# A change to a kernel

A Trainium2 kernel in raw Bass. Each change is traced through the code before it is run; then its result is given, and at the end why.

## The inputs

From the reference program:

~~~python
D_MODEL = 1024
BATCH = 1
SEQ = 256
DEPTH = 2
HEAD_DIM = 64
MIX_WIDTH = D_MODEL
GROUP_WIDTH = MIX_WIDTH // 2
N_HEADS = GROUP_WIDTH // HEAD_DIM
CONV_WIDTH = 31
MOBA_BLOCK = 256
MOBA_TOPK = 3
MOBA_Q_CHUNK = 32
NSA_KV_HEADS = 2
NSA_KV_WIDTH = NSA_KV_HEADS * HEAD_DIM
NSA_CMP_LEN = 32
NSA_CMP_STRIDE = 16
NSA_CMP_HIDDEN = 256
NSA_SEL_BLOCK = 64
NSA_TOPN = 16
NSA_WINDOW = 512
NSA_Q_CHUNK = 64
NSA_FORCE = 1e4
SWA_KV_HEADS = 2
SWA_KV_WIDTH = SWA_KV_HEADS * HEAD_DIM
SWA_WINDOW = 128
BAND_Q_BLOCK = 128
EPS = 1e-6
NEG = -1e30
TINY = 1e-30
EVEN_SIZES = (GROUP_WIDTH, GROUP_WIDTH, GROUP_WIDTH, GROUP_WIDTH, GROUP_WIDTH, GROUP_WIDTH, GROUP_WIDTH)
ODD_SIZES = (GROUP_WIDTH, NSA_KV_WIDTH, NSA_KV_WIDTH, NSA_KV_WIDTH, NSA_KV_WIDTH, NSA_KV_WIDTH,
             NSA_KV_WIDTH, 3 * N_HEADS, GROUP_WIDTH, GROUP_WIDTH, SWA_KV_WIDTH, SWA_KV_WIDTH, GROUP_WIDTH)
EVEN_IN = sum(EVEN_SIZES)
ODD_IN = sum(ODD_SIZES)
CHUNK = 64
MIX_WIDTH_2 = D_MODEL
D_FF = 2816
def setup_inputs(seed=0):
    out = dict(first_inputs(seed))
    for name, value in second_inputs(seed + 1).items():
        if name != "x":
            out[name + "_2"] = value
    return out
def setup_inputs(seed=0):
    import zlib
    import numpy as np
    out = dict(_drawn_inputs(seed))
    spreads = {}
    factors = {'norm_g': 2.797,
     'a_conv_b': 2.84,
     'a_ln_g': 5.279,
     'a_ln_b': 6.472,
     'b_qnorm_g': 8.0,
     'b_knorm_g': 8.0,
     'c_qnorm_g': 8.0,
     'c_knorm_cmp_g': 43.163,
     'c_knorm_slc_g': 8.0,
     'c_knorm_win_g': 8.0,
     'c_pos_k': 8.0,
     'c_pos_v': 43.056,
     'c_k_b1': 8.0,
     'c_k_b2': 35.782,
     'c_v_b1': 42.148,
     'c_v_b2': 25.993,
     'd_qnorm_g': 8.0,
     'd_knorm_g': 8.0,
     'd_sinks': 47.624,
     'a0_2': 20.44,
     'k_k_2': 200.0,
     'ln_x_b_2': 200.0,
     'ffn1_norm_2': 7.391,
     'mix_norm_2': 2.989,
     'w_lora_up_2': 8.0,
     'a_lora_up_2': 4.396,
     'k_a_2': 8.0,
     'r_k_2': 3.867,
     'ln_x_w_2': 45.834,
     'ffn2_norm_2': 7.537}
    for name, (base, spread) in spreads.items():
        noise = np.random.default_rng([zlib.crc32(name.encode()), seed]).standard_normal(out[name].shape)
        drawn = base * np.exp(spread * noise) if base else spread * noise
        out[name] = jnp.asarray(drawn.astype(out[name].dtype))
    for name, factor in factors.items():
        out[name] = (out[name] * factor).astype(out[name].dtype)
    return out
~~~

## The kernel

This version passes the check below. Parts that the changes do not touch are left out, as marked.

~~~python
from contextlib import ExitStack
import numpy as np
import concourse.bass as bass
from concourse import mybir
ALU = mybir.AluOpType
ACT = mybir.ActivationFunctionType
F32 = mybir.dt.float32
F32R = mybir.dt.float32r
AX_X = mybir.AxisListType.X
P = 128
T = 256
D = 1024
KT = D // P
NTT = T // P
DFF = 2816
FT = DFF // P
HD = 64
NH = 8
# ... lines 19 to 21 left out
CH = 64
NCH = T // CH
NSLOT = 6
SS = 2
RING = 3 * SS
# ... lines 27 to 35 left out
        self.at, self.n = {}, 0
    def add(self, name, width):
        self.at[name] = (self.n, width)
# ... lines 39 to 81 left out
    half = HD // 2
# ... lines 83 to 91 left out
        for jj in range(2):
# ... lines 93 to 97 left out
        for jj in range(2):
# ... lines 99 to 233 left out
SPLIT = {kind: split_plan(kind) for kind in ("even", "odd", "mix")}
# ... lines 235 to 246 left out
    return sum(len(SPLIT[p[0]][0]) for p in PHASES[:n] if p[0] in SPLIT)
# ... lines 248 to 262 left out
def build(nc, x_in, stream, params, csts, bias_in, lora_in, gains_in, vb2, sinks, out):
    ctx = ExitStack()
    with ctx:
        def sb(name, *shape):
            return ctx.enter_context(nc.sbuf_tensor(name, [P, *shape], F32))
        def flat(ap):
            return ap.rearrange("p a b -> p (a b)")
        names = {}
        def sem(name):
            if name not in names:
                names[name] = ctx.enter_context(nc.semaphore(name))
            return names[name]
        PS = ctx.enter_context(nc.psum_tensor("PS", [P, 8, 512], F32))
        Wr = sb("weight_ring", NSLOT, KT, P)
        X = sb("x_res", NTT, D)
        YT = sb("yT", KT, T)
# ... lines 279 to 289 left out
        def cst(name, lo=0, n=None):
            o, w = CST.at[name]
            return CSTt[:, o + lo:o + (w if n is None else lo + n)]
        ident = cst("ident")
# ... lines 294 to 301 left out
        PROJ_END = 2 * (RING * D + KT * T)
        SPLIT_END = PROJ_END + 2 * SS * T
        place = [0]
        def at(*shape):
            n = int(np.prod(shape))
            o = place[0]
            place[0] = o + n
            assert o + n <= ARENA, o + n
            a = arena[:, o:o + n]
            if len(shape) == 1:
                return a
            letters = "abcdef"[:len(shape)]
            return a.rearrange(f"p ({' '.join(letters)}) -> p {' '.join(letters)}",
                               **{c: s for c, s in zip(letters, shape)})
# ... lines 316 to 319 left out
        place[0] = PROJ_END
        ZA = at(4, T)
# ... lines 322 to 325 left out
        S = at(3, 2, SPAN)
# ... lines 327 to 333 left out
        ZB = at(4, T)
# ... lines 335 to 351 left out
        place[0] = shared_end
        Q2 = at(4, T)
        KSW = at(2, T)
        KD = at(T)
        X2 = at(2, 2, T)
# ... lines 357 to 384 stand in the diff
        gS = at(4, T)
        kkr = at(4, T)
        csum = at(4, T)
        em = at(4, T)
        en = at(4, T)
        ep = at(4, T)
        qR, kR = at(2, T), at(2, T)
        Vret = at(NTT, 512)
# ... lines 393 to 401 stand in the diff
            return slice(q * CH, (q + 1) * CH)
        def later_columns(a, s):
            return a.rearrange("p m (b two i) -> p m b two i", two=2, i=s)[:, :, :, 1, :]
        AU = [flat(a).rearrange("p (a n) -> p a n", a=2) for a in (em, csum)]
        Mt = flat(en).rearrange("p (c j n) -> p c j n", c=2, n=P)
        aw = AW.rearrange("p a b c d -> p (a b c d)")
        Sst3 = aw[:, 0:3 * 4 * P].rearrange("p (c j n) -> p c j n", c=3, j=4)
        EM = aw[:, 3 * 4 * P:4 * 4 * P].rearrange("p (j n) -> p j n", j=4)
        RpT = rS
        Yl = kh
        def bc(ap, n):
            return ap.unsqueeze(2).broadcast_to([ap.shape[0], ap.shape[1], n])
        def rep(ap, n):
            return ap.unsqueeze(1).broadcast_to([ap.shape[0], n, ap.shape[1]])
        def banks(a, n=2):
            return PS[:, a:a + n, :].rearrange("p a b -> p (a b)")
        def chunks_of(a, g):
            return banks(a).rearrange("p (q m t) -> p m q t", q=2, t=CH)[:, 4 * g:4 * g + 4]
        def bank2(a, w):
            return banks(a).rearrange("p (a b) -> p a b", b=w)
# ... lines 422 to 430 left out
            def wait(self, n):
                self.eng.wait_ge(self.sem, n)
# ... lines 433 to 506 left out
        def _(pe):
# ... lines 508 to 534 left out
                    pe.wait_ge(sem("job_out"), jb0 + n)
                elif n >= 4:
                    pe.wait_ge(sem("job_out"), jb0 + n - 3)
# ... lines 538 to 561 left out
                ins.then_inc(sem("job_made"), 1)
# ... lines 563 to 640 left out
                pe.wait_ge(sem("job_out"), jb0 + 14)
# ... lines 642 to 699 left out
                pe.wait_ge(sem("job_out"), jb0 + 5)
# ... lines 701 to 706 left out
                    pe.wait_ge(sem("job_out"), jb0 + 7)
# ... lines 708 to 747 left out
                        pe.wait_ge(sem("job_out"), jb0 + 10)
# ... lines 749 to 756 left out
                        pe.wait_ge(sem("job_out"), jb0 + 11)
# ... lines 758 to 774 left out
                pe.wait_ge(sem("job_out"), jb0 + 14)
# ... lines 776 to 825 left out
            def mixer(l, tile0, jb0, n):
                J = lambda i: job("mix", tile0, jb0, i)
# ... lines 828 to 849 left out
                for j in range(2):
# ... lines 851 to 865 stand in the diff
                        for j in range(4):
# ... lines 867 to 900 stand in the diff
                    for j in range(2):
                        for c2 in range(NTT):
# ... lines 903 to 905 left out
                            for q in range(2):
                                c = 2 * c2 + q
                                if c:
# ... lines 909 to 933 stand in the diff
                            o = j * CH
                            for q in range(2):
                                tokens = slice(g * P + q * CH, g * P + (q + 1) * CH)
                                for e in range(2):
                                    rows = slice(e * HD, (e + 1) * HD)
# ... lines 939 to 955 stand in the diff
                        pe.wait_ge(sem("xi_made"), 2 * l * (INV_STEPS + 1) + 2 * s + g + 1)
                        later = later_columns(XI[:, g], 2 << s)
# ... lines 958 to 969 left out
                    for g in range(2):
# ... lines 971 to 973 left out
                        for m in range(4):
                            for q in range(2):
                                for a in range(2):
                                    ins = pe.matmul(PS[half(q), 4 + 2 * g + a, m * P:m * P + CH // 2],
# ... lines 978 to 999 stand in the diff
                        o = PS[:, b, j * P:(j + 1) * P]
                        pe.matmul(o, Btok[half(q), g, j * P:(j + 1) * P], AU[g][half(q), 1, j * P:(j + 1) * P],
                                  start=(j == 0), stop=False, skip_group_check=True)
                        ins = pe.matmul(o, Ktok[half(q), g, j * P:(j + 1) * P], Vtok[half(q), g, j * P:(j + 1) * P],
                                        start=False, stop=last, skip_group_check=True)
                    return ins
                def carried(c, b):
                    for j in range(4):
# ... lines 1008 to 1048 stand in the diff
                for j in range(2):
# ... lines 1050 to 1055 stand in the diff
                            ins = pe.matmul(PS[:, 6 + j, :], cst("blk"), flat(sw[:, 2 * j:2 * j + 2, :]),
                                            start=True, stop=True)
# ... lines 1058 to 1060 left out
                out_projection("mix", tile0, n, y_wait)
# ... lines 1062 to 1072 left out
        def _(act):
# ... lines 1074 to 1076 left out
            def rstd(n):
                act.preload_act_table_set("natural_log_exp_and_others")
                for t in range(NTT):
                    if n:
                        act.wait_ge(sem("x_made"), 4 * (n - 1) + 2 * t + 2)
                    elif t == 0:
                        act.wait_ge(sem("x_loaded"), 16 * NTT)
# ... lines 1084 to 1096 left out
            def split_to(count):
                tiles, last, _ = SPLIT[now["kind"]]
                for q in range(now["done"], count):
                    tile = now["tile0"] + tiles[q]
                    act.wait_ge(*loaded(tile))
                    if q >= RING:
                        act.wait_ge(sem("job_made"), now["jb0"] + last[tiles[q - RING]] + 1)
                    act.activation(Wh[:, q % RING], Wr[:, tile % NSLOT], ACT.Copy).then_inc(sem("tile_hi"), 1)
                now["done"] = max(now["done"], count)
# ... lines 1106 to 1116 left out
            def job_made(jb0, n):
                split_to(SPLIT[now["kind"]][2][n])
                act.wait_ge(sem("job_made"), jb0 + n + 1)
                return PS[:, job_bank(now["kind"], n), :]
# ... lines 1121 to 1123 left out
                act.activation(dst, ps[:, 0:width], ACT.Copy).then_inc(sem("job_out"), 1)
# ... lines 1125 to 1152 left out
            def even_layer(jb0, hn0):
                for n in range(2):
                    act.activation(flat(ugate[:, 2 * n:2 * n + 2, :]), job_made(jb0, n), ACT.Sigmoid)\
                       .then_inc(sem("job_out"), 1)
                for n in range(2, 4):
                    act.activation(flat(conv[:, 2 * n - 4:2 * n - 2, :]), job_made(jb0, n), ACT.Copy)\
                       .then_inc(sem("job_out"), 1)
                for n in range(4, 8):
                    dst = Q1 if n < 6 else K1
# ... lines 1162 to 1164 left out
                    act.activation(V[:, n - 8, :], job_made(jb0, n), ACT.Copy).then_inc(sem("job_out"), 1)
                act.preload_act_table_set("natural_log_exp_and_others")
                headnorms("even", hn0, [(i, 4 + i) for i in range(4)])
                for n in range(10, 14):
                    dst = ZB if n < 12 else ZA
                    j = 2 * (n % 2)
                    act.activation(flat(dst[:, j:j + 2, :]), job_made(jb0, n), ACT.Silu).then_inc(sem("job_out"), 1)
# ... lines 1172 to 1187 left out
                    act.activation(X2[HD:P, n, :, 0:T - 1], ps[HD:P, :, 1:T], ACT.Copy).then_inc(sem("job_out"), 1)
# ... lines 1189 to 1193 left out
                    act.activation(flat(dst[:, j:j + 2, :]), job_made(jb0, n), ACT.Copy).then_inc(sem("job_out"), 1)
# ... lines 1195 to 1209 left out
                    act.activation(gates[:, n - 5, :], ps[:, SPAN:SPAN + 24], ACT.Copy).then_inc(sem("job_out"), 1)
# ... lines 1211 to 1220 left out
                act.wait_ge(sem("job_out"), jb0 + 7)
# ... lines 1222 to 1242 left out
                        act.wait_ge(sem("job_out"), jb0 + 12)
# ... lines 1244 to 1249 left out
                        act.wait_ge(sem("job_out"), jb0 + 14)
# ... lines 1251 to 1284 left out
            def ffn(tile0, f0, n):
                split_gu(tile0, f0, 1)
                split_down(tile0, f0, 0)
                def step(i, it=None):
                    s = i % SS
                    act.wait_ge(sem("gu_made"), turns(it, FLOOP, f0 + i + 1))
                    act.activation(sg[:, s, :], PS[:, 4 + s, 0:T], ACT.Silu).then_inc(sem("silu_made"), 1)
                    act.wait_ge(sem("act_made"), turns(it, FLOOP, f0 + i + 1))
                    act.activation(Ah[:, s, :], aT[:, s, :], ACT.Copy).then_inc(sem("act_hi"), 1)
# ... lines 1294 to 1306 left out
            def mixer(l, jb0):
                act.wait_ge(sem("const_loaded"), CONSTS)
                def raw_copy(n):
# ... lines 1310 to 1312 left out
                    act.activation(raw[:, n % 2, :, 1:T + 1], ps, ACT.Copy).then_inc(sem("job_out"), 1)
# ... lines 1314 to 1333 left out
                act.activation(flat(gS), banks(4), ACT.Copy).then_inc(sem("g_copied"), 1)
                act.wait_ge(sem("kkr_made"), l + 1)
                act.activation(flat(kksq), flat(kkr), ACT.Square).then_inc(sem("kksq_made"), 1)
# ... lines 1337 to 1339 left out
                act.preload_act_table_set("natural_log_exp_and_others")
                act.wait_ge(sem("csum_made"), l + 1)
# ... lines 1342 to 1359 stand in the diff
                        if dst is None:
                            ins = act.activation(heads_first(c2), PS[:, b + c2, :].rearrange("p (h n) -> p h n", n=HD),
                                                 ACT.Copy)
# ... lines 1363 to 1370 stand in the diff
                    act.activation(flat(Osq[:, 2 * e:2 * e + 2, :]), PS[:, e, :], ACT.Square)
                    ins = act.activation(flat(Oret[:, 2 * e:2 * e + 2, :]), PS[:, e, :], ACT.Copy)
                ins.then_inc(sem("osq_made"), 1)
                act.wait_ge(sem("oss_made"), l + 1)
# ... lines 1375 to 1397 stand in the diff
                inv_root(flat(aS), banks(6), 1.0 / HD, cst("lneps")).then_inc(sem("gn_rs_made"), 1)
            for n, (kind, l, tile0, jb0, f0, hn0) in enumerate(PHASES):
# ... lines 1400 to 1415 left out
        def _(dve):
# ... lines 1417 to 1438 left out
            def split_to(count):
                tiles, last, _ = SPLIT[now["kind"]]
                for q in range(now["done"], count):
                    tile = now["tile0"] + tiles[q]
                    dve.wait_ge(sem("tile_hi"), now["before"] + q + 1)
                    dve.tensor_tensor(Wl[:, q % RING], Wr[:, tile % NSLOT], Wh[:, q % RING], ALU.subtract)\
                       .then_inc(sem("tile_lo"), 1)
                now["done"] = max(now["done"], count)
# ... lines 1447 to 1516 left out
                dve.wait_ge(sem("job_out"), jb0 + 4)
# ... lines 1518 to 1540 left out
                dve.wait_ge(sem("job_out"), jb0 + 14)
# ... lines 1542 to 1556 left out
                    dve.wait_ge(sem("job_out"), jb0 + kv + 1)
# ... lines 1558 to 1673 left out
            def mixer(l, jb0):
# ... lines 1675 to 1677 left out
                def shift(n, dst):
                    split_for(n)
                    dve.wait_ge(sem("job_out"), jb0 + n + 1)
# ... lines 1681 to 1699 left out
                dve.tensor_tensor(flat(em), flat(csum), flat(sw), ALU.subtract).then_inc(sem("csum_made"), 1)
# ... lines 1701 to 1707 left out
                dve.tensor_scalar(flat(sw), banks(6), 1e-24, None, ALU.max).then_inc(sem("kkss_bounded"), 1)
# ... lines 1709 to 1712 left out
                done.wait(done(dve.scalar_tensor_tensor(flat(kh), flat(kh), 1.0, flat(kS), ALU.add, ALU.mult)))
                split_for(8)
                dve.wait_ge(sem("kkrs_made"), l + 1)
                done.wait(done(dve.tensor_tensor(flat(kkr), flat(kkr), flat(sw), ALU.mult)))
# ... lines 1717 to 1719 left out
                ins.then_inc(sem("rk_made"), 1)
                split_for(9)
                dve.wait_ge(sem("decay_exp"), l + 1)
                done.wait(done(dve.tensor_tensor(flat(csum), flat(kkr), flat(aS), ALU.mult)))
                dve.tensor_tensor(flat(csum), flat(csum), flat(en), ALU.mult)
                dve.scalar_tensor_tensor(flat(em), flat(kkr), -1.0, flat(em), ALU.mult, ALU.mult)
                k = done(dve.tensor_tensor(flat(en), flat(en), flat(kh), ALU.mult))
# ... lines 1727 to 1754 stand in the diff
                        dve.wait_ge(sem("rstate_made"), 3 * l + c)
                        for j in range(2):
# ... lines 1757 to 1770 stand in the diff
                        m = 5 * g + i
# ... lines 1772 to 1776 left out
                           .then_inc(sem("l_masked"), 1)
# ... lines 1778 to 1785 stand in the diff
                    for g in range(2):
                        dve.wait_ge(sem("xg_made"), 2 * (INV_STEPS * l + s) + g + 1)
                        later = later_columns(XI[:, g], 2 << s).rearrange("p (s a) b i -> p s a b i", a=2)
                        more = banks(4 + 2 * g).rearrange("p (a s n) -> p s a n", a=2, n=P)[:, :, :, 0:CH // 2]                            .rearrange("p s a (b i) -> p s a b i", i=2 << s)
# ... lines 1790 to 1827 stand in the diff
                dve.wait_ge(sem("gn_sum"), 2 * l + 1)
# ... lines 1829 to 1831 left out
                done.wait(done(dve.tensor_tensor(flat(Yl), flat(Yl), flat(aS), ALU.mult)))
# ... lines 1833 to 1836 left out
                done.wait(done(dve.tensor_tensor(flat(Yl), flat(Yl), flat(vS), ALU.add)))
                dve.tensor_tensor(flat(YT[:, 0:4, :]), flat(Yl), flat(gS), ALU.mult).then_inc(sem("y_mix_made"), 1)
# ... lines 1839 to 1871 left out
~~~

## The check

Each version is built for the chip and then run in the instruction-level simulator with its race detector on. The run must end, and the outputs must be finite and agree with the reference within bounds. A version can fail by a data race, a semaphore race, a deadlock, NaN or inf, wrong values, a read of memory that it has not written, or a refusal by the build. The simulator fills memory that was never written with NaN and refuses most reads of bytes that still belong to an earlier tile.

## Change 1, to the kernel above

~~~diff
--- before.py
+++ after.py
@@ -357,28 +357,29 @@
         R = at(2, 16, 32)
         quarters = sg
         place[0] = 0
-        AW = at(NTT, NH, 2, HD)
-        Btok, Ktok, Vtok = at(NTT, 512), at(NTT, 512), at(NTT, 512)
-        matrices = place[0]
         Lab, LakT, LrbT, LrkT = (at(2, NH, CH) for _ in range(4))
-        assert place[0] <= PROJ_END
-        place[0] = matrices + 4 * 2 * NH * CH
-        qW, kW = at(2, T), at(2, T)
-        tR = at(2, T)
-        Kwtok = at(NTT, 256)
-        STm = at(2, 2, 2, P)
+        XI = at(2, NH, CH)
+        YI = at(2, 4, P)
+        GI = at(2, NH, CH // 2)
         RS = at(3, 2, P)
         Oret = at(4, T)
         ret_rs = at(4 * T)
         assert place[0] <= PROJ_END
         place[0] = PROJ_END
         kh = at(4, T)
+        chunk_end = at(4, NCH)
+        inputs = place[0]
         raw = at(2, 2, T + 1)
         shifted = at(2, T)
-        chunk_end = at(4, NCH)
         wg = at(2, T)
         twd = at(T)
         sgd = at(T)
+        inputs_end = place[0]
+        place[0] = inputs
+        AW = at(NTT, NH, 2, HD)
+        Kwtok = at(NTT, 256)
+        assert place[0] <= inputs_end
+        place[0] = inputs_end
         kS, rS, vS = at(4, T), at(4, T), at(4, T)
         sw = at(4, T)
         aS = at(4, T)
@@ -393,9 +394,10 @@
         gret = at(4, T)
         kksq = YT[:, 0:4, :]
         Osq = YT[:, 4:8, :]
-        XI = flat(kkr).rearrange("p (g m n) -> p g m n", g=2, n=CH)
-        YI = flat(kS).rearrange("p (g s n) -> p g s n", g=2, n=P)
-        GI = flat(aS)[:, 0:2 * NH * CH // 2].rearrange("p (g m n) -> p g m n", g=2, n=CH // 2)
+        by_token = lambda a: flat(a).rearrange("p (t n) -> p t n", t=NTT)
+        Btok, Ktok, Vtok = by_token(kS), by_token(YT[:, 0:4, :]), by_token(kkr)
+        qW, kW = aS[:, 0:2, :], aS[:, 2:4, :]
+        STm = flat(kh).rearrange("p (e j c n) -> p e j c n", e=2, j=2, c=2)
         def place_of(j, e):
             return 4 * e + j
         def half(q):
@@ -851,15 +853,14 @@
                     ins = pe.matmul(PS[:, 6 + j, :], cst("blk"), flat(kksq[:, 2 * j:2 * j + 2, :]),
                                     start=True, stop=True)
                 ins.then_inc(sem("kkss_made"), 1)
-                for i in range(5, 13):
+                for i in range(5, 10):
                     J(i)
-                pe.wait_ge(sem("job_out"), jb0 + 13)
-                pe.matmul(PS[:, 1, :], cst("swap"), flat(qR[:]), start=True, stop=True).then_inc(sem("rot_made"), 1)
-                pe.matmul(PS[:, 2, :], cst("swap"), flat(kR[:]), start=True, stop=True).then_inc(sem("rot_made"), 1)
-                pe.wait_ge(sem("g_copied"), l + 1)
-                pe.wait_ge(sem("tilde_made"), l + 1)
-                for i, src in enumerate((em, csum, en, vS)):
-                    b = 4 + 2 * (i % 2)
+                pe.wait_ge(sem("job_out"), jb0 + 9)
+                pe.matmul(PS[:, 0, :], cst("swap"), flat(qR[:]), start=True, stop=True).then_inc(sem("rot_made"), 1)
+                pe.matmul(PS[:, 3, :], cst("swap"), flat(kR[:]), start=True, stop=True).then_inc(sem("rot_made"), 1)
+                J(10)
+                def turned(i):
+                    src, b = (em, csum, en, vS)[i], 4 + 2 * (i % 2)
                     if i >= 2:
                         pe.wait_ge(sem("tok_copied"), 4 * l + i - 1)
                     for c2 in range(NTT):
@@ -867,34 +868,49 @@
                             ins = pe.transpose(PS[:, b + c2, j * P:(j + 1) * P],
                                                src[:, j, c2 * P:(c2 + 1) * P], ident)
                     ins.then_inc(sem("tok_made"), 1)
+                pe.wait_ge(sem("g_copied"), l + 1)
+                pe.wait_ge(sem("tilde_made"), l + 1)
+                turned(0)
+                turned(1)
+                pe.wait_ge(sem("rot_read"), 2 * l + 2)
+                J(11)
+                turned(2)
+                turned(3)
                 pe.wait_ge(sem("ret_qk_made"), l + 1)
+                pe.wait_ge(sem("job_out"), jb0 + 12)
+                for c2 in range(NTT):
+                    for j in range(2):
+                        ins = pe.transpose(PS[:, 3, (2 * c2 + j) * P:(2 * c2 + j + 1) * P],
+                                           kW[:, j, c2 * P:(c2 + 1) * P], ident)
+                ins.then_inc(sem("kw_made"), 1)
                 for j in range(2):
                     for c2 in range(NTT):
                         cc = slice(c2 * P, (c2 + 1) * P)
                         for e in range(2):
                             rows = slice(e * HD, (e + 1) * HD)
-                            ins = pe.matmul(PS[:, 3 * (1 - e), (2 * j + c2) * P:(2 * j + c2 + 1) * P],
+                            ins = pe.matmul(PS[:, 1 + e, (2 * j + c2) * P:(2 * j + c2 + 1) * P],
                                             kR[rows, j, cc], qR[rows, j, cc], start=True, stop=True)
                             if j == 1 and c2 == NTT - 1:
                                 ins.then_inc(sem("st_made"), 1)
-                for c2 in range(NTT):
-                    for j in range(2):
-                        ins = pe.transpose(PS[:, 1, (2 * c2 + j) * P:(2 * c2 + j + 1) * P],
-                                           kW[:, j, c2 * P:(c2 + 1) * P], ident)
-                ins.then_inc(sem("kw_made"), 1)
+                J(12)
                 pe.wait_ge(sem("kw_copied"), l + 1)
-                pe.wait_ge(sem("st_masked"), 2 * l + 2)
+                pe.wait_ge(sem("tok_copied"), 4 * l + 4)
                 for c in range(3):
                     c2, q = c // 2, c % 2
-                    b = (2, 3, 0)[c]
                     rows = slice(q * CH, (q + 1) * CH)
                     for j in range(2):
                         for e in range(2):
-                            ins = pe.matmul(PS[e * HD:(e + 1) * HD, b, j * P:(j + 1) * P],
+                            ins = pe.matmul(PS[e * HD:(e + 1) * HD, 4 + c, j * P:(j + 1) * P],
                                             Kwtok[rows, c2, (2 * j + e) * HD:(2 * j + e + 1) * HD],
                                             Vret[rows, c2, (2 * e + j) * P:(2 * e + j + 1) * P],
                                             start=True, stop=True)
                     ins.then_inc(sem("kv_made"), 1)
+                pe.wait_ge(sem("st_masked"), 2 * l + 2)
+                pe.wait_ge(sem("rk_made"), l + 1)
+                for j in range(2):
+                    ins = pe.matmul(PS[:, 2 + j, :], cst("blk"), flat(sw[:, 2 * j:2 * j + 2, :]), start=True, stop=True)
+                ins.then_inc(sem("rks_made"), 1)
+                pe.wait_ge(sem("job_out"), jb0 + 13)
                 pe.wait_ge(sem("rstate_made"), 3 * l + 3)
                 for e in range(2):
                     rows = slice(e * HD, (e + 1) * HD)
@@ -909,25 +925,12 @@
                                     ins = pe.matmul(o[:, q * CH:(q + 1) * CH], RS[rows, c - 1, j, :],
                                                     qW[rows, j, c * CH:(c + 1) * CH], start=False, stop=(q == 1))
                     ins.then_inc(sem("oret_made"), 1)
-                pe.wait_ge(sem("osq_made"), l + 1)
-                for e in range(2):
-                    ins = pe.matmul(PS[:, 2 + e, :], cst("ones"), flat(Osq[:, 2 * e:2 * e + 2, :]), start=True, stop=True)
-                ins.then_inc(sem("oss_made"), 1)
-                pe.wait_ge(sem("tok_copied"), 4 * l + 3)
-                pe.wait_ge(sem("rk_made"), l + 1)
-                for j in range(2):
-                    ins = pe.matmul(PS[:, 4 + j, :], cst("blk"), flat(sw[:, 2 * j:2 * j + 2, :]), start=True, stop=True)
-                ins.then_inc(sem("rks_made"), 1)
-                pe.wait_ge(sem("y_ret_made"), l + 1)
-                pe.wait_ge(sem("bonus_made"), l + 1)
                 prods = ((csum, em), (em, csum), (en, em), (csum, ep), (en, ep))
                 for g in range(2):
                     cc = slice(g * P, (g + 1) * P)
                     for i, (lhs, rhs) in enumerate(prods):
                         m = 5 * g + i
                         b = 4 + 2 * (m % 2)
-                        if m == 1:
-                            pe.wait_ge(sem("tok_copied"), 4 * l + 4)
                         if m >= 2:
                             pe.wait_ge(sem("l_masked"), 10 * l + m - 1)
                         for j in range(4):
@@ -939,17 +942,24 @@
                                     ins = pe.matmul(PS[half(q), b + e, o:o + CH], lhs[rows, j, tokens],
                                                     rhs[rows, j, tokens], start=True, stop=True)
                         ins.then_inc(sem("l_made"), 1)
+                    if g == 0:
+                        pe.wait_ge(sem("bonus_made"), l + 1)
+                        pe.wait_ge(sem("osq_made"), l + 1)
+                        for e in range(2):
+                            ins = pe.matmul(PS[:, 2 + e, :], cst("ones"), flat(Osq[:, 2 * e:2 * e + 2, :]),
+                                            start=True, stop=True)
+                        ins.then_inc(sem("oss_made"), 1)
+                pe.wait_ge(sem("ret_rs_made"), l + 1)
                 for g in range(2):
                     pe.wait_ge(sem("l_masked"), 10 * l + 5 * g + 3)
                     for j in range(4):
                         for e in range(2):
                             h = 2 * j + e
                             for q in range(2):
-                                ins = pe.matmul(PS[half(q), 2 * g + q, h * HD:(h + 1) * HD],
+                                ins = pe.matmul(PS[half(q), 2 + g, h * HD:(h + 1) * HD],
                                                 LakT[half(q), g, place_of(j, e), :],
                                                 Vtok[half(q), g, h * HD:(h + 1) * HD], start=True, stop=True)
                     ins.then_inc(sem("w1_made"), 1)
-                pe.wait_ge(sem("w1_copied"), 2 * l + 2)
                 pe.wait_ge(sem("l_masked"), 10 * l + 10)
                 for s in range(INV_STEPS):
                     for g in range(2):
@@ -978,22 +988,15 @@
                                                     YI[half(a), g, m, q * CH:(q + 1) * CH],
                                                     GI[half(a), g, 4 * q + m, :], start=True, stop=True)
                         ins.then_inc(sem("xg_made"), 1)
+                pe.wait_ge(sem("w1_copied"), 2 * l + 2)
                 for g in range(2):
                     pe.wait_ge(sem("xi_made"), 2 * l * (INV_STEPS + 1) + 2 * INV_STEPS + g + 1)
                     for h in range(NH):
                         for q in range(2):
-                            ins = pe.matmul(PS[half(q), 4 * g + 2 * q + h // 4, (h % 4) * P:(h % 4 + 1) * P],
+                            ins = pe.matmul(PS[half(q), 2 * g + h // 4, (h % 4) * P:(h % 4 + 1) * P],
                                             XI[half(q), g, place_of(h // 2, h % 2), :],
                                             AW[half(q), g, h].rearrange("p a b -> p (a b)"), start=True, stop=True)
                     ins.then_inc(sem("au_made"), 1)
-                pe.wait_ge(sem("au_copied"), 4 * l + 4)
-                for j in range(4):
-                    for c in (1, 2):
-                        g, q = c // 2, c % 2
-                        ins = pe.matmul(PS[:, c - 1, j * P:(j + 1) * P], AU[g][half(q), 0, j * P:(j + 1) * P],
-                                        Btok[half(q), g, j * P:(j + 1) * P], start=True, stop=True)
-                        if j == 3:
-                            ins.then_inc(sem("m_made"), 1)
                 def own(c, b, last):
                     g, q = c // 2, c % 2
                     for j in range(4):
@@ -1008,41 +1011,56 @@
                         ins = pe.matmul(PS[:, b, j * P:(j + 1) * P], Mt[:, c - 1, j, :], Sst3[:, c - 1, j, :],
                                         start=False, stop=True, skip_group_check=True)
                     return ins
-                own(0, 6, True).then_inc(sem("state_sum"), 1)
-                own(1, 7, False)
-                for g in range(2):
+                def transition(c):
+                    g, q = c // 2, c % 2
+                    for j in range(4):
+                        ins = pe.matmul(PS[:, 3 + c, j * P:(j + 1) * P], AU[g][half(q), 0, j * P:(j + 1) * P],
+                                        Btok[half(q), g, j * P:(j + 1) * P], start=True, stop=True)
+                    ins.then_inc(sem("m_made"), 1)
+                def au_ready(g):
+                    pe.wait_ge(sem("au_copied_act"), 2 * l + g + 1)
+                    pe.wait_ge(sem("au_copied_dve"), 2 * l + g + 1)
+                def reads(g):
                     for j in range(4):
                         for q in range(2):
                             for e in range(2):
                                 h, o = 2 * j + e, (4 * g + j) * CH
-                                ins = pe.matmul(PS[half(e), 2 + q, o:o + CH], AU[g][half(q), 0, h * HD:(h + 1) * HD],
+                                ins = pe.matmul(PS[half(e), q, o:o + CH], AU[g][half(q), 0, h * HD:(h + 1) * HD],
                                                 LrbT[half(q), g, place_of(j, e), :], start=True, stop=True)
                     ins.then_inc(sem("rp_made"), 1)
-                pe.wait_ge(sem("m_masked"), l + 1)
-                pe.wait_ge(sem("state_made"), 3 * l + 1)
-                carried(1, 7).then_inc(sem("state_sum"), 1)
-                own(2, 0, False)
-                for g in range(2):
+                def local(g):
                     for j in range(4):
                         for part in range(2):
                             for q in range(2):
                                 for e in range(2):
                                     h, o = 2 * j + e, (4 * g + j) * CH
                                     lhs = AU[g][half(q), 1] if part == 0 else Vtok[half(q), g]
-                                    ins = pe.matmul(PS[half(e), 4 + q, o:o + CH], lhs[:, h * HD:(h + 1) * HD],
+                                    ins = pe.matmul(PS[half(e), 2 + q, o:o + CH], lhs[:, h * HD:(h + 1) * HD],
                                                     (LrbT, LrkT)[part][half(q), g, place_of(j, e), :],
                                                     start=(part == 0), stop=(part == 1))
-                    if g == 0:
-                        ins.then_inc(sem("yl_made"), 1)
-                        pe.wait_ge(sem("state_made"), 3 * l + 2)
-                        carried(2, 0).then_inc(sem("state_sum"), 1)
-                    else:
-                        ins.then_inc(sem("yl_made"), 1)
+                    ins.then_inc(sem("yl_made"), 1)
+                au_ready(0)
+                own(0, 6, True).then_inc(sem("state_sum"), 1)
+                transition(1)
+                own(1, 7, False)
+                au_ready(1)
+                transition(2)
+                reads(0)
+                pe.wait_ge(sem("m_masked"), 2 * l + 1)
+                pe.wait_ge(sem("state_made"), 3 * l + 1)
+                carried(1, 7).then_inc(sem("state_sum"), 1)
+                own(2, 4, False)
+                reads(1)
+                pe.wait_ge(sem("m_masked"), 2 * l + 2)
+                pe.wait_ge(sem("state_made"), 3 * l + 2)
+                carried(2, 4).then_inc(sem("state_sum"), 1)
+                local(0)
+                local(1)
                 pe.wait_ge(sem("rp_added"), 2 * l + 2)
                 pe.wait_ge(sem("state_made"), 3 * l + 3)
                 for j in range(4):
                     for c in range(1, 4):
-                        ins = pe.matmul(PS[:, 2 + j // 2, (j % 2) * T + c * CH:(j % 2) * T + (c + 1) * CH],
+                        ins = pe.matmul(PS[:, j // 2, (j % 2) * T + c * CH:(j % 2) * T + (c + 1) * CH],
                                         Sst3[:, c - 1, j, :], RpT[:, j, c * CH:(c + 1) * CH], start=True, stop=True)
                 ins.then_inc(sem("ys_made"), 1)
                 pe.wait_ge(sem("y_sum_made"), l + 1)
@@ -1050,6 +1068,8 @@
                     ins = pe.matmul(PS[:, 4 + j, :], cst("blk"), flat(Yl[:, 2 * j:2 * j + 2, :]), start=True, stop=True)
                 ins.then_inc(sem("gn_sum"), 1)
                 def y_wait(k):
+                    if k == 4:
+                        pe.wait_ge(sem("y_ret_made"), 2 * l + 2)
                     if k == 5:
                         pe.wait_ge(sem("ysq_made"), l + 1)
                         for j in range(2):
@@ -1342,18 +1362,18 @@
                 act.activation(flat(em), flat(em), ACT.Exp, scale=-KAPPA)
                 act.activation(flat(ep), flat(csum), ACT.Exp, scale=-KAPPA)
                 act.activation(flat(en), flat(csum), ACT.Exp, scale=KAPPA).then_inc(sem("decay_exp"), 1)
+                act.activation(flat(qR), job_made(jb0, 7), ACT.Copy).then_inc(sem("job_out"), 1)
+                split_to(SPLIT["mix"][2][8])
                 act.wait_ge(sem("kkss_bounded"), l + 1)
                 done.wait(done(act.activation(flat(sw), flat(sw), ACT.Ln, scale=KK_SCALE)))
                 act.activation(flat(sw), flat(sw), ACT.Exp, scale=-0.5, bias=cst("kkb")).then_inc(sem("kkrs_made"), 1)
-                for n, dst in ((7, qR), (8, kR)):
-                    act.activation(flat(dst), job_made(jb0, n), ACT.Copy).then_inc(sem("job_out"), 1)
+                act.activation(flat(kR), job_made(jb0, 8), ACT.Copy).then_inc(sem("job_out"), 1)
                 for n in (9, 10):
                     act.activation(Vret[:, n - 9, :], job_made(jb0, n), ACT.Copy).then_inc(sem("job_out"), 1)
-                for n in (11, 12):
-                    act.activation(flat(gret[:, 2 * n - 22:2 * n - 20, :]), job_made(jb0, n), ACT.Silu)\
-                       .then_inc(sem("job_out"), 1)
+                split_to(SPLIT["mix"][2][11])
                 heads_first = lambda c2: AW[:, c2, :, 0, :]
-                for i, dst in enumerate((None, Btok, Ktok, Vtok)):
+                def tok_copied(i):
+                    dst = (None, Btok, Ktok, Vtok)[i]
                     act.wait_ge(sem("tok_made"), 4 * l + i + 1)
                     b = 4 + 2 * (i % 2)
                     for c2 in range(NTT):
@@ -1363,8 +1383,18 @@
                         else:
                             ins = act.activation(dst[:, c2, :], PS[:, b + c2, :], ACT.Copy)
                     ins.then_inc(sem("tok_copied"), 1)
+                def gate_made(n):
+                    act.activation(flat(gret[:, 2 * n - 22:2 * n - 20, :]), job_made(jb0, n), ACT.Silu)\
+                       .then_inc(sem("job_out"), 1)
+                tok_copied(0)
+                tok_copied(1)
+                act.preload_act_table(ACT.Silu)
+                gate_made(11)
+                tok_copied(2)
+                tok_copied(3)
                 act.wait_ge(sem("kw_made"), l + 1)
-                act.activation(flat(Kwtok), PS[:, 1, :], ACT.Copy).then_inc(sem("kw_copied"), 1)
+                act.activation(flat(Kwtok), PS[:, 3, :], ACT.Copy).then_inc(sem("kw_copied"), 1)
+                gate_made(12)
                 act.preload_act_table_set("natural_log_exp_and_others")
                 for e in range(2):
                     act.wait_ge(sem("oret_made"), 2 * l + e + 1)
@@ -1375,23 +1405,21 @@
                 inv_root(ret_rs, banks(2), 1.0 / P).then_inc(sem("ret_rs_made"), 1)
                 for g in range(2):
                     act.wait_ge(sem("w1_made"), 2 * l + g + 1)
-                    for q in range(2):
-                        ins = act.activation(AW[half(q), g, :, 1, :],
-                                             PS[half(q), 2 * g + q, :].rearrange("p (h n) -> p h n", n=HD), ACT.Copy)
-                    ins.then_inc(sem("w1_copied"), 1)
+                    act.activation(AW[:, g, :, 1, :], PS[:, 2 + g, :].rearrange("p (h n) -> p h n", n=HD), ACT.Copy)\
+                       .then_inc(sem("w1_copied"), 1)
                 for s in range(INV_STEPS):
                     for g in range(2):
                         act.wait_ge(sem("yi_made"), 2 * (INV_STEPS * l + s) + g + 1)
                         act.activation(flat(YI[:, g]), PS[:, g, :], ACT.Copy).then_inc(sem("yi_copied"), 1)
                 for g in range(2):
                     act.wait_ge(sem("au_made"), 2 * l + g + 1)
-                    act.activation(AU[g][half(0)].rearrange("p a (h n) -> p a h n", n=HD),
-                                   banks(4 * g)[half(0)].rearrange("p (h a n) -> p a h n", a=2, n=HD), ACT.Copy)\
-                       .then_inc(sem("au_copied"), 1)
+                    act.activation(AU[g][:, :, 0:4 * HD].rearrange("p a (h n) -> p a h n", n=HD),
+                                   PS[:, 2 * g, :].rearrange("p (h a n) -> p a h n", a=2, n=HD), ACT.Copy)\
+                       .then_inc(sem("au_copied_act"), 1)
                 for g in range(2):
                     act.wait_ge(sem("yl_made"), 2 * l + 2)
                     tokens = Yl[:, :, g * P:(g + 1) * P].rearrange("p j (q t) -> p j q t", q=2)
-                    act.activation(tokens, chunks_of(4, g), ACT.Copy).then_inc(sem("yl_copied"), 1)
+                    act.activation(tokens, chunks_of(2, g), ACT.Copy).then_inc(sem("yl_copied"), 1)
                 act.wait_ge(sem("y_centred"), l + 1)
                 act.activation(flat(sw), flat(Yl), ACT.Square).then_inc(sem("ysq_made"), 1)
                 act.wait_ge(sem("gn_sum"), 2 * l + 2)
@@ -1727,28 +1755,32 @@
                 done.wait(k)
                 done.wait(done(dve.tensor_copy(chunk_end, ep.rearrange("p j (c t) -> p j c t", c=NCH)[:, :, :, CH - 1])))
                 dve.tensor_tensor(flat(ep), flat(ep), flat(rS), ALU.mult).then_inc(sem("tilde_made"), 1)
+                for i, (a, s_) in enumerate(((qW, "sinq"), (kW, "sink"))):
+                    dve.wait_ge(sem("rot_made"), 2 * l + i + 1)
+                    dve.tensor_tensor(a, PS[:, 3 * i, :].rearrange("p (j t) -> p j t", j=2),
+                                      rep(cst(s_), 2), ALU.mult).then_inc(sem("rot_read"), 1)
                 for n in range(10, 13):
                     split_for(n)
-                for i, (a, c_, s_) in enumerate(((qR, "cosq", "sinq"), (kR, "cosk", "sink"))):
-                    dve.wait_ge(sem("rot_made"), 2 * l + i + 1)
-                    k = done(dve.tensor_tensor(tR, PS[:, 1 + i, :].rearrange("p (j t) -> p j t", j=2),
-                                               rep(cst(s_), 2), ALU.mult))
+                dve.wait_ge(sem("job_out"), jb0 + 9)
+                for a, c_ in ((qR, "cosq"), (kR, "cosk")):
                     k = done(dve.tensor_tensor(a, a, rep(cst(c_), 2), ALU.mult))
-                    done.wait(k)
-                    done.wait(done(dve.tensor_tensor(a, a, tR, ALU.add)))
+                done.wait(k)
+                dve.wait_ge(sem("rot_read"), 2 * l + 2)
+                for a, turned in ((qR, qW), (kR, kW)):
+                    k = done(dve.tensor_tensor(a, a, turned, ALU.add))
+                done.wait(k)
                 dve.tensor_tensor(flat(qW), flat(qR), cst("QW"), ALU.mult)
                 dve.tensor_tensor(flat(kW), flat(kR), cst("KW"), ALU.mult).then_inc(sem("ret_qk_made"), 1)
                 dm = cst("DM").rearrange("p (e j n) -> p e j n", e=2, j=2)
                 for e in range(2):
                     dve.wait_ge(sem("st_made"), 2 * l + e + 1)
                     for j in range(2):
-                        ins = dve.tensor_tensor(STm[:, e, j], PS[:, 3 * (1 - e), 256 * j:256 * j + 256]
+                        ins = dve.tensor_tensor(STm[:, e, j], PS[:, 1 + e, 256 * j:256 * j + 256]
                                                 .rearrange("p (c n) -> p c n", c=2), rep(dm[:, e, j, :], 2), ALU.mult)
                     ins.then_inc(sem("st_masked"), 1)
                 for c in range(3):
-                    b = (2, 3, 0)[c]
                     dve.wait_ge(sem("kv_made"), 3 * l + c + 1)
-                    kv = PS[:, b, 0:256].rearrange("p (j n) -> p j n", j=2)
+                    kv = PS[:, 4 + c, 0:256].rearrange("p (j n) -> p j n", j=2)
                     if c == 0:
                         dve.tensor_copy(RS[:, 0], kv).then_inc(sem("rstate_made"), 1)
                     else:
@@ -1757,14 +1789,9 @@
                             ins = dve.scalar_tensor_tensor(RS[:, c, j, :], RS[:, c - 1, j, :], cst("g64", j, 1),
                                                            kv[:, j, :], ALU.mult, ALU.add)
                         ins.then_inc(sem("rstate_made"), 1)
-                dve.wait_ge(sem("job_out"), jb0 + 13)
-                dve.wait_ge(sem("osq_made"), l + 1)
-                done.wait(done(dve.tensor_tensor(flat(Oret), flat(Oret), flat(gret), ALU.mult)))
-                dve.wait_ge(sem("ret_rs_made"), l + 1)
-                dve.tensor_tensor(flat(YT[:, 4:8, :]), flat(Oret), ret_rs, ALU.mult).then_inc(sem("y_ret_made"), 1)
                 dve.wait_ge(sem("rks_made"), l + 1)
                 dve.wait_ge(sem("tok_made"), 4 * l + 4)
-                dve.tensor_tensor(flat(vS), banks(4), flat(vS), ALU.mult).then_inc(sem("bonus_made"), 1)
+                dve.tensor_tensor(flat(vS), banks(2), flat(vS), ALU.mult).then_inc(sem("bonus_made"), 1)
                 dsts = (("XI", "M2"), (Lab, "SL"), (LakT, "SU"), (LrbT, "IU"), (LrkT, "IU"))
                 for g in range(2):
                     for i, (dst, mask) in enumerate(dsts):
@@ -1778,8 +1805,23 @@
                 for g in range(2):
                     dve.wait_ge(sem("l_masked"), 10 * l + 5 * g + 1)
                     dve.tensor_tensor(XI[:, g], XI[:, g], rep(cst("I64"), NH), ALU.add).then_inc(sem("xi_made"), 1)
+                def retention(part):
+                    heads = slice(2 * (part % 2), 2 * (part % 2) + 2)
+                    if part < 2:
+                        dve.wait_ge(sem("job_out"), jb0 + 13)
+                        dve.wait_ge(sem("osq_made"), l + 1)
+                        dve.tensor_tensor(flat(Oret[:, heads, :]), flat(Oret[:, heads, :]), flat(gret[:, heads, :]),
+                                          ALU.mult).then_inc(sem("ret_gated"), 1)
+                    else:
+                        dve.wait_ge(sem("ret_gated"), 2 * l + part - 1)
+                        dve.wait_ge(sem("ret_rs_made"), l + 1)
+                        dve.tensor_tensor(flat(YT[:, 4 + heads.start:4 + heads.stop, :]), flat(Oret[:, heads, :]),
+                                          ret_rs[:, heads.start * T:heads.stop * T], ALU.mult)\
+                           .then_inc(sem("y_ret_made"), 1)
                 for s in range(INV_STEPS):
                     for g in range(2):
+                        if g == 1 and s < 4:
+                            retention(s)
                         dve.wait_ge(sem("gi_made"), 2 * (INV_STEPS * l + s) + g + 1)
                         dve.tensor_tensor(GI[:, g], bank2(4 + 2 * g, P)[:, :, 0:CH // 2], rep(cst(f"M{4 << s}"), NH),
                                           ALU.mult).then_inc(sem("gi_masked"), 1)
@@ -1790,38 +1832,43 @@
                         dve.tensor_tensor(later, later, more, ALU.add).then_inc(sem("xi_made"), 1)
                 for g in range(2):
                     dve.wait_ge(sem("au_made"), 2 * l + g + 1)
-                    dve.tensor_copy(AU[g][half(1)].rearrange("p a (h n) -> p a h n", n=HD),
-                                    banks(4 * g + 2)[half(1)].rearrange("p (h a n) -> p a h n", a=2, n=HD))\
-                       .then_inc(sem("au_copied"), 1)
-                dve.wait_ge(sem("au_made"), 2 * l + 2)
-                em_at = done(dve.tensor_tensor(EM, rep(cst("BD"), 4), bc(chunk_end[:, :, 0], P), ALU.mult))
-                done.wait(em_at)
-                dve.wait_ge(sem("state_sum"), 3 * l + 1)
-                dve.tensor_tensor(Sst3[:, 0], PS[:, 6, :].rearrange("p (j n) -> p j n", j=4), EM, ALU.mult)\
-                   .then_inc(sem("state_made"), 1)
-                dve.wait_ge(sem("m_made"), 2 * l + 2)
-                mt = Mt.rearrange("p c j n -> p (c j) n")
-                done.wait(done(dve.tensor_tensor(mt, bank2(0, P), rep(cst("BD"), 8), ALU.mult)))
-                dve.tensor_tensor(mt, mt, rep(ident, 8), ALU.add).then_inc(sem("m_masked"), 1)
-                dve.wait_ge(sem("state_made"), 3 * l + 1)
-                done.wait(done(dve.tensor_tensor(EM, rep(cst("BD"), 4), bc(chunk_end[:, :, 1], P), ALU.mult)))
-                for g in range(2):
+                    dve.tensor_copy(AU[g][:, :, 4 * HD:].rearrange("p a (h n) -> p a h n", n=HD),
+                                    PS[:, 2 * g + 1, :].rearrange("p (h a n) -> p a h n", a=2, n=HD))\
+                       .then_inc(sem("au_copied_dve"), 1)
+                def decay_made(c):
+                    return done(dve.tensor_tensor(EM, rep(cst("BD"), 4), bc(chunk_end[:, :, c], P), ALU.mult))
+                def transition_masked(c):
+                    dve.wait_ge(sem("m_made"), 2 * l + c)
+                    mt = Mt[:, c - 1]
+                    done.wait(done(dve.tensor_tensor(mt, PS[:, 3 + c, :].rearrange("p (j n) -> p j n", j=4),
+                                                     rep(cst("BD"), 4), ALU.mult)))
+                    dve.tensor_tensor(mt, mt, rep(ident, 4), ALU.add).then_inc(sem("m_masked"), 1)
+                def state(c):
+                    dve.wait_ge(sem("state_sum"), 3 * l + c + 1)
+                    dve.tensor_tensor(Sst3[:, c], PS[:, (6, 7, 4)[c], :].rearrange("p (j n) -> p j n", j=4),
+                                      EM, ALU.mult).then_inc(sem("state_made"), 1)
+                def reads_added(g):
                     dve.wait_ge(sem("rp_made"), 2 * l + 2)
                     cc = slice(g * P, (g + 1) * P)
-                    dve.tensor_tensor(RpT[:, :, cc].rearrange("p j (q t) -> p j q t", q=2), chunks_of(2, g),
+                    dve.tensor_tensor(RpT[:, :, cc].rearrange("p j (q t) -> p j q t", q=2), chunks_of(0, g),
                                       ep[:, :, cc].rearrange("p j (q t) -> p j q t", q=2), ALU.add)\
                        .then_inc(sem("rp_added"), 1)
-                for c in (1, 2):
-                    dve.wait_ge(sem("state_sum"), 3 * l + c + 1)
-                    dve.tensor_tensor(Sst3[:, c], PS[:, 7 if c == 1 else 0, :].rearrange("p (j n) -> p j n", j=4),
-                                      EM, ALU.mult).then_inc(sem("state_made"), 1)
-                    if c == 1:
-                        dve.wait_ge(sem("state_made"), 3 * l + 2)
-                        done.wait(done(dve.tensor_tensor(EM, rep(cst("BD"), 4), bc(chunk_end[:, :, 2], P), ALU.mult)))
+                done.wait(decay_made(0))
+                state(0)
+                transition_masked(1)
+                dve.wait_ge(sem("state_made"), 3 * l + 1)
+                done.wait(decay_made(1))
+                transition_masked(2)
+                state(1)
+                dve.wait_ge(sem("state_made"), 3 * l + 2)
+                done.wait(decay_made(2))
+                for g in range(2):
+                    reads_added(g)
+                state(2)
                 dve.wait_ge(sem("yl_copied"), 2 * l + 2)
                 dve.wait_ge(sem("ys_made"), l + 1)
                 for jj in range(2):
-                    ys = PS[:, 2 + jj, :].rearrange("p (j t) -> p j t", j=2)[:, :, CH:T]
+                    ys = PS[:, jj, :].rearrange("p (j t) -> p j t", j=2)[:, :, CH:T]
                     yl = Yl[:, 2 * jj:2 * jj + 2, CH:T]
                     ins = dve.tensor_tensor(yl, yl, ys, ALU.add)
                 ins.then_inc(sem("y_sum_made"), 1)
~~~

### Trace

1. Hunks in the diff's order.
- Allocation: `Lab..LrkT`, `XI`, `YI`, `GI`, `RS`, `Oret`, `ret_rs` start at 0; `AW` and `Kwtok` overlay `raw..sgd`; `chunk_end` moves up.
- Aliases: `Btok`=kS, `Ktok`=YT[0:4], `Vtok`=kkr, `qW`/`kW`=halves of aS, `STm`=kh.
- PE, front: rotation in banks 0 and 3, J(10..12) interleaved with the transposes, `kw` in bank 3, scores in banks 1 and 2, `kv` in 4..6, `rks` in 2 and 3.
- PE, middle: `oss` moves between the products, `w1` in 2 and 3, `au` in 0..3.
- PE, tail: `transition`, `reads`, `local`; banks 0..7; `m_made`, `m_masked`, `au_copied_act`, `au_copied_dve`; `y_wait` takes `y_ret_made`.
- ACT: `gate_made`, `tok_copied(i)`, earlier splits, AU by column halves.
- DVE: `rot_read`, `retention`, split state steps.

2. Space. The low region takes 4096+1024+1024+512+768+1024+1024 = 9472 words against PROJ_END = 2*(6*1024+8*256) = 16384. `raw..sgd` is 1028+512+512+256+256 = 2564 words; AW 2048 + Kwtok 512 = 2560. Both asserts hold.

3. Are the low buffers written while the projections still use that region? RS waits on `kv_made`, Oret on `oret_made`, Lab and XI on `l_made`. PE issues all three after `J(12)`, and the Trainium skill's TensorE page says matmuls complete in program order. AW, Btok, Ktok, Vtok and Kwtok, which ACT may write before J(12) ends, now lie outside the low region. No overlap.

4. Do the aliases overwrite live data?
- Btok, Ktok and Vtok are written after `tok_made`, which follows `tilde_made`. The printed reads of kS and kkr come before that, and kksq was read by the earlier `kkss` matmuls.
- qW goes into aS after `done.wait(done(... flat(kkr), flat(aS) ...))`.
- STm goes into kh after `en*kh`, whose `done` count `k` is waited.
- Ktok ends with `own(2,4)`. YT[0:4] is rewritten after `gn_sum`, later still on PE.
- Yl=kh is written after `yl_made`, beyond the STm reads.
- AW replaces raw after `tilde_made`. How the pad column of raw is set is in lines left out; the old raw place also lay under the other layers' buffers.

5. Rotation. PE waits `jb0 + 9`, so jobs 0..8 are out, then writes banks 0 and 3. DVE multiplies both into qW and kW with `rot_read` 2l+1 and 2l+2. The cosine writes to qR and kR follow both `rot_made` waits, so the matmul reads are over. The adds wait on `done` and on `rot_read`. J(11) waits on `rot_read` 2l+2, and J(12) is later still.

6. Do banks collide before the inverse? `job_bank` is left out; the waits fit four rotating banks.
- `kw` in bank 3 waits `jb0 + 12`, so job 11 is out.
- Scores use banks 1 and 2, whose jobs 9 and 10 are inside that count.
- `kv` in 4, 5, 6 waits `tok_copied` 4l+4.
- `rks` in 2 and 3 follows `st_masked` 2l+2 and `kw_copied`.
- `oret` in 0 and 1 waits `jb0 + 13`.
- Product m=0 in 4 and 5 follows `rstate_made` 3l+3; m=1 is in 6 and 7; m=2 waits `l_masked`.
- `oss` in 2 and 3 waits `bonus_made`; `w1` there waits `ret_rs_made`.
Each reuse is ordered after the last read.

7. Row tiles: `w1` now writes `PS[half(q), 2 + g, ...]` from rows `half(q)`, where q formerly chose the bank; `au` likewise. Can two row tiles clash in one bank? q=0 writes partitions 0..63 and q=1 writes 64..127. The skill's PSUM page gives the vendor's warning against different row tiles in one bank, but its measured error is for one bank and one quadrant. The quadrants here are disjoint. A residual risk remains if a checker applies the warning literally. The single ACT copy over all partitions follows both through `w1_made`.

8. `au`: banks 0,1 for g=0 and 2,3 for g=1. Banks 2 and 3 are freed by `w1_copied` 2l+2. Banks 0 and 1 held the YI copies, consumed before the final `xi_made`. ACT reads bank 2g into columns 0..255 of AU and DVE reads bank 2g+1 into 256..511. Banks and bytes are disjoint, and each engine has its own semaphore, so increments of two engines cannot be mistaken for each other.

9. State tail by hand.
- PE: own(0) bank 6, transition(1) bank 4, own(1) bank 7, transition(2) bank 5, reads(0) banks 0 and 1.
- DVE: decay 0, state(0) → `state_made` 3l+1; mask 1 → `m_masked` 2l+1; decay 1; mask 2; then `state_sum` 3l+2.
- PE carried(1) needs `m_masked` 2l+1 and `state_made` 3l+1, both already produced. own(2,4) reuses bank 4 after mask 1. reads(1) precedes carried(2), so `rp_made` 2l+2 arrives for `reads_added`, which precedes state(2).
- `ys` overwrites banks 0 and 1 after `rp_added` 2l+2; `local` uses 2 and 3 after both AU copies. `gn_sum` in 4 and 5 follows `state_made` 3l+3.
- EM is rewritten only after the `state_made` that read it.
The chain runs to its end.

10. Retention. Parts 0 and 1 raise `ret_gated` to 2l+1 and 2l+2; parts 2 and 3 wait for exactly those and for `ret_rs_made`. The masks go up to M64 at `4 << s`, so s reaches 4 and all four parts run. YT[4:8] overwrites Osq after `oss` was read, since `ret_rs_made` follows. `y_wait` at k=4 waits 2l+2.

11. Can the splits deadlock? DVE runs `split_for(10..12)` before `ret_qk_made`. ACT runs `gate_made(12)` only after `kw_made`, which needs `ret_qk_made`. If the count for job 12 exceeded the one ACT reaches with `split_to(SPLIT["mix"][2][11])`, DVE would wait on `tile_hi` for ever. `split_plan` is left out. The six-slot ring with calls ahead of each job's wait suits a plan that runs ahead, in which case 11 covers 12; the printed lines do not prove a cycle. The earlier `split_to(...[8])` follows job 7, and DVE sets `kkss_bounded` before `split_for(8)`, so no printed wait loops there.

12. Operands: DVE and ACT take one PSUM input per instruction, PSUM writes are matmuls or transposes in fp32, and each output is at most 512 columns of one bank. `preload_act_table(ACT.Silu)` is a builder call whose definition is not printed.

13. Weighing. No certain fault follows from the printed lines. The riskiest new access is STm, Btok, Ktok and Vtok in borrowed buffers, closed by `tilde_made` and the waited `done` counts. Remaining doubts are the split count of job 12 (a hang) and two row tiles in one bank (a conflict). The forecast is a pass, with the hang as the main alternative.

Verdict before the run: it passes the check (chance of passing: 73 in 100).

### Result

The version passed the check. It also gave the right result on a Trainium2 chip.

## Why change 1 passed

A near version failed with a data race:

~~~text
PsumBankConflict: PSUM bank conflict (core 0): DVE READ(PS) and the earlier PE WRITE(PS) both use PSUM bank 0, partitions 0-31, and nothing orders them: the earlier instruction is PE instruction #4404 and engine DVE is only synchronized with PE instructions through #4383.
Prior Instruction I-4368 :  PE Matmult out=[dt.float32@PS_set+448:[[4096, 64], [1, 64]]] in=[dt.float32@arena_set+2752:[[35100, 64], [1, 64]], dt.float32@arena_set+27540:[[35100, 64], [1, 64]]] start_tensor_calc=True stop_tensor_calc=True tile_size=(64, 64) tile_position=(0, 0) 
[cut]
~~~

From that version to this one:

~~~diff
--- before.py
+++ after.py
@@ -1849,5 +1849,5 @@
                                       EM, ALU.mult).then_inc(sem("state_made"), 1)
                 def reads_added(g):
-                    dve.wait_ge(sem("rp_made"), 2 * l + g + 1)
+                    dve.wait_ge(sem("rp_made"), 2 * l + 2)
                     cc = slice(g * P, (g + 1) * P)
                     dve.tensor_tensor(RpT[:, :, cc].rearrange("p j (q t) -> p j q t", q=2), chunks_of(0, g),
~~~

The easiest break was the read of the `reads` results. `reads(0)` and `reads(1)` both write `PS[half(e), q, ...]`, banks 0 and 1, at columns `(4 * g + j) * CH`: 0 to 255 for g=0, 256 to 511 for g=1. `chunks_of(0, g)` lets DVE read only its own columns, so no bytes overlap, but the banks and partitions are shared. `reads_added` therefore waits `rp_made` at 2l+2 for both values of g, which holds the first DVE read until `reads(1)` has finished.

The near version waited 2l+g+1, so g=0 could start after `reads(0)` alone. The message names a PE write at PS+448, with 64 columns and `tile_position=(0, 0)`. That column is (4*1+3)*64, so the write is g=1, j=3, in bank 0. DVE was synchronized with PE only through #4383, and the writer is #4404. The rule is in the message and on the Trainium skill's PSUM page: two engines need ordering per bank and quadrant, even at disjoint columns.

PE cannot stall on this wait: `reads(1)` comes before `carried(2, 4)`, and DVE's `state(2)` comes after `reads_added`. This version passed the simulator and, separately, gave the right result on the chip; the near version on a chip: not run.

The trace in hindsight. The forecast was right. Step 9 came nearest: it placed `reads(0)` in banks 0 and 1 and had `rp_made` 2l+2 arrive, but used that only to show the chain ends. It never set DVE's read for g=0 against the `reads(1)` write in the same banks. Step 13 named the borrowed buffers as riskiest instead. Step 6 rested on the left-out `job_bank`, step 10 on the left-out `INV_STEPS`, and step 11 on the left-out `split_plan`. The pass settles step 11's doubt: job 12's split does not hang. It also settles step 7's: the checker accepts `w1` and `au` from two row tiles in one bank on disjoint partitions, and the chip run gave the right result with them.

To carry over. When one engine fills a PSUM bank in several groups and another reads it group by group, check that the first read waits for the last group's write, or that each next group's write waits for the read before it, because disjoint columns of a bank on the same partitions still conflict.
